# A change to a kernel

A Trainium2 kernel in raw Bass for eight cores. Each change is traced through the code before it is run; then its result is given, and at the end why.

## The inputs

From the reference program:

~~~python
D_MODEL = 1024
BATCH = 8
SEQ = 2048
DEPTH = 4
N_META = 16
EXPAND = 2
D_INNER = EXPAND * D_MODEL
POOL_WINDOWS = (2, 4, 8, 16)
N_POOL_GROUPS = len(POOL_WINDOWS)
POOL_GROUP = D_INNER // N_POOL_GROUPS
GLA_HEADS = 4
GLA_DK_TOTAL = D_INNER // 2
GLA_DK = GLA_DK_TOTAL // GLA_HEADS
GLA_DV = D_INNER // GLA_HEADS
GATE_RANK = 16
GATE_TAU = 16.0
CHUNK = 64
EPS = 1e-6
N_POOL_LAYERS = (DEPTH + 1) // 2
N_GLA_LAYERS = DEPTH // 2
GLA_IN = 2 * GLA_DK_TOTAL + 2 * D_INNER + GATE_RANK
kernel_name = "hybrid_pool_gla_meta_trunk"
def setup_inputs(seed: int = 0) -> dict:
    key = jax.random.key(seed)
    ks = jax.random.split(key, 16)
    f32 = jnp.float32
    nrm = lambda k, shape, s: jax.random.normal(k, shape, f32) * s
    return {
        "x": nrm(ks[0], (BATCH, SEQ, D_MODEL), 1.0),
        "meta": nrm(ks[1], (N_META, D_MODEL), 1.0),
        "final_norm": 1.0 + nrm(ks[2], (D_MODEL,), 0.02),
        "pool_norm": 1.0 + nrm(ks[3], (N_POOL_LAYERS, D_MODEL), 0.02),
        "pool_w_in": nrm(ks[4], (N_POOL_LAYERS, D_MODEL, 2 * D_INNER), D_MODEL ** -0.5),
        "pool_w_grp": nrm(ks[5], (N_POOL_LAYERS, N_POOL_GROUPS, POOL_GROUP, POOL_GROUP), POOL_GROUP ** -0.5),
        "pool_scale": 1.0 + nrm(ks[6], (N_POOL_LAYERS, D_INNER), 0.02),
        "pool_w_out": nrm(ks[7], (N_POOL_LAYERS, D_INNER, D_MODEL), D_INNER ** -0.5),
        "gla_norm": 1.0 + nrm(ks[8], (N_GLA_LAYERS, D_MODEL), 0.02),
        "gla_w_in": nrm(ks[9], (N_GLA_LAYERS, D_MODEL, GLA_IN), D_MODEL ** -0.5),
        "gla_w_gate2": nrm(ks[10], (N_GLA_LAYERS, GATE_RANK, GLA_DK_TOTAL), GATE_RANK ** -0.5),
        "gla_b_gate": nrm(ks[11], (N_GLA_LAYERS, GLA_DK_TOTAL), 0.1),
        "gla_head_norm": 1.0 + nrm(ks[12], (N_GLA_LAYERS, D_INNER), 0.02),
        "gla_w_out": nrm(ks[13], (N_GLA_LAYERS, D_INNER, D_MODEL), D_INNER ** -0.5),
    }
~~~

## The kernel

This version passes the check below. Parts that the changes do not touch are left out, as marked.

~~~python
from contextlib import ExitStack
import heapq
import numpy as np
import concourse.bass as bass
import concourse.mybir as mybir
from concourse.bass_utils import run_bass_kernel_spmd
F32 = mybir.dt.float32
BF16 = mybir.dt.bfloat16
AF = mybir.ActivationFunctionType
ALU = mybir.AluOpType
D = 1024
SEQ = 2048
NMETA = 16
L = SEQ + NMETA
NT = 17
DI = 2048
WINS = (2, 4, 8, 16)
EPS = 1e-6
ENGS = ("pe", "act", "dve", "pool", "sp")
class Buf:
    __slots__ = ("name", "lw", "rd", "psum", "lo", "hi", "phase", "over")
    def __init__(self, name, psum=False, lo=None, hi=None, phase=None):
        self.name = name
        self.lw = None
        self.rd = []
        self.psum = psum
        self.lo, self.hi, self.phase = lo, hi, phase
        self.over = []
class Op:
    __slots__ = ("i", "eng", "fn", "deps", "dur", "tail", "sem", "bytes", "idx", "semval", "done", "prio", "users", "nd", "vc", "start", "lat", "port", "boost")
class Prog:
    SEM = 120.0
    PE_SLACK = 200.0
    DMA_NS_PER_BYTE = 1.0 / 270.0
    DMA_FIX = 2200.0
    def __init__(self):
        self.ops = []
        self.dsems = {}
        self.boost = 0.0
    def _touch(self, op, reads, writes):
        deps = {}
        def need(o, raw):
            if o is None or o is op:
                return
            deps[o.i] = deps.get(o.i, False) or raw
# ... lines 46 to 69 left out
    def _new(self, eng, fn, reads, writes, dur, tail):
        op = Op()
        op.i = len(self.ops)
        op.eng, op.fn, op.dur, op.tail = eng, fn, dur, tail
        op.sem, op.bytes, op.lat, op.port, op.boost = None, 0, 0.0, False, self.boost
        op.prio = (op.i, op.i)
        self.ops.append(op)
        self._touch(op, reads, writes)
        return op
    def op(self, eng, fn, reads, writes, dur, tail=150.0, port=False):
        o = self._new(eng, fn, reads, writes, dur, tail)
        o.port = port
        return o
    def dma(self, queue, sem, fn, reads, writes, nbytes, lat=0.0):
        op = self._new(queue, fn, reads, writes, 570.0 if queue == "pool" else 60.0, 0.0)
        op.lat = lat
        op.sem, op.bytes = sem, nbytes
        self.dsems.setdefault(sem, 0)
        return op
# ... lines 89 to 103 left out
        def release(o):
            t = 0.0
            for d in o.deps:
                do = ops[d]
                lat = self.SEM + (self.PE_SLACK if o.eng == "pe" else 0.0)
                if do.eng == o.eng and do.sem is None:
                    lat = 0.0
                t = max(t, do.done + lat)
            heapq.heappush(future[o.eng], (t, o.prio, o.i))
# ... lines 113 to 232 left out
    def emit(self, nc, E):
        esem = {e: E(nc.semaphore("s_" + e)) for e in ENGS}
        dsem = {s: E(nc.semaphore("d_" + s)) for s in self.dsems}
        block = E(nc.Block())
        def replay(e, h):
            for waits, o in self.q[e]:
                for k, v in waits.items():
                    h.wait_ge(esem[k] if k in esem else dsem[k], v)
                ins = o.fn(h)
                if ins is None:
                    continue
                if o.sem is not None:
                    ins.then_inc(dsem[o.sem], 16)
                else:
                    ins.then_inc(esem[e], 1)
        @block.tensor
        def _(h):
            replay("pe", h)
        @block.scalar
        def _(h):
            replay("act", h)
        @block.vector
        def _(h):
            replay("dve", h)
        @block.gpsimd
        def _(h):
            replay("pool", h)
        @block.sync
        def _(h):
            replay("sp", h)
def host_consts():
    c = np.zeros((128, 512), np.float32)
    c[:, 320:336] = np.tile(np.concatenate([np.triu(np.ones((16, 16), np.float32)), np.zeros((16, 16), np.float32)]), (4, 1))
    c[:, 0:128] = c[:, 128:256] = np.triu(np.ones((128, 128), np.float32))
    inv = np.ones((4, 16), np.float32)
    for g, w in enumerate(WINS):
        for t in range(16):
            inv[g, t] = float(w) / min(t + 1, w)
    c[:, 256:320] = inv.reshape(1, 64)
    return c
BLOCKS = [([0, 1], 0, 144)] + [([2 * k, 2 * k + 1], 144 + 256 * (k - 1), 256) for k in range(1, 8)] + [([16], 1936, 128)]
NB = len(BLOCKS)
BOOST = 8000.0
LAZY = 4
LZ = (1,)
FT = NB - 2
FB = NB - 2
GROUPS = (1, 3, 2, 0)
LAG = {2: 2, 4: 2, 8: 4, 16: 4}
def tile_col0(i):
    return 0 if i == 0 else NMETA + (i - 1) * 128
def free_n(ap):
    n = 1
    for s in ap.shape[1:]:
        n *= s
    return n
def build(n_layers=4):
    nc = bass.Bass("TRN2", target_bir_lowering=False, dynamic_dma_scratch_size=4096)
    dt = lambda name, shape: nc.dram_tensor(name, shape, F32, kind="ExternalInput").ap()
# ... lines 292 to 298 left out
    out = nc.dram_tensor("out", [128, 8 * SEQ], F32, kind="ExternalOutput").ap()
    P = Prog()
    es = ExitStack()
    E = es.enter_context
    sb = lambda name, shape, dtype: E(nc.sbuf_tensor(name, shape, dtype))
    hS = sb("h", [128, 8 * L], F32)
    hB = [hS[:, 8 * c0:8 * (c0 + n)].rearrange("p (k n) -> p k n", k=8) for _, c0, n in BLOCKS]
    hnT = sb("hnT", [128, 8, L], BF16)
    Wt = [[sb("W%d%d" % (s, p), [128, 4096], BF16) for p in range(4)] for s in range(2)]
# ... lines 308 to 315 left out
    gT = sb("gT", [128, 40], F32)
    epsc = sb("epsc", [128, 1], F32)
    Wglr = sb("Wglr", [128, 8, 32], BF16)
    wg2 = sb("wg2", [128, 512], BF16)
# ... lines 320 to 323 left out
    PS = [E(nc.psum_tensor("ps%d" % i, [128, 512], F32)) for i in range(8)]
    bank = [Buf("bank%d" % i, psum=True) for i in range(8)]
    hb = [Buf("h%d" % i) for i in range(NB)]
    hnTb = [Buf("hnT%d" % i) for i in range(NT)]
    Wb = [[[Buf("W%d%d%d" % (s, p, q)) for q in range(4)] for p in range(4)] for s in range(2)]
    b_vec, b_gT = Buf("vec"), Buf("gT")
    b_glrT = [Buf("glrT%d" % i) for i in range(NB)]
    b_wglr, b_wg2 = Buf("wglr"), [Buf("wg2a"), Buf("wg2b")]
    b_sqA = Buf("sqA")
    b_sqh_, b_sql_ = [Buf("sqh0"), Buf("sqh1")], [Buf("sql0"), Buf("sql1")]
    plan = [
        ("Eq", 0, F32, [128, 2, 256]), ("Ek", 2048, F32, [128, 2, 256]),
        ("qe0", 4096, BF16, [128, 2, 256]), ("qe1", 5120, BF16, [128, 2, 256]),
        ("ke0", 6144, BF16, [128, 2, 256]), ("ke1", 7168, BF16, [128, 2, 256]),
        ("kd0", 8192, BF16, [128, 2, 2, 128]), ("kd1", 9216, BF16, [128, 2, 2, 128]),
        ("vb0", 10240, BF16, [128, 512]), ("vb1", 11264, BF16, [128, 512]), ("vb2", 12288, BF16, [128, 512]),
        ("el0", 13312, F32, [128, 2, 2]), ("el1", 13344, F32, [128, 2, 2]),
        ("el2", 13376, F32, [128, 2, 2]), ("el3", 13408, F32, [128, 2, 2]),
        ("U0", 13440, F32, [128, 4, 272]), ("S0", 13440, F32, [128, 512]), ("S1", 15488, F32, [128, 512]),
        ("SB", 17792, F32, [128, 4, 272]), ("la", 17792, F32, [128, 2, 256]), ("Sb00", 19840, BF16, [128, 512]), ("Sb01", 20864, BF16, [128, 512]),
        ("sg0", 22144, F32, [128, 2, 256]), ("gs0", 22144, F32, [128, 2, 256]),
        ("sg1", 24192, F32, [128, 2, 256]), ("gs1", 24192, F32, [128, 2, 256]),
        ("Y0", 26240, BF16, [128, 4, 256]), ("sz0", 26240, BF16, [128, 4, 256]),
        ("Y1", 28288, BF16, [128, 4, 256]), ("sz1", 28288, BF16, [128, 4, 256]),
        ("Y2", 30336, BF16, [128, 4, 256]), ("sz2", 30336, BF16, [128, 4, 256]),
        ("U1", 32384, F32, [128, 4, 272]), ("onesf", 0, F32, [128, 128]), ("sqT", 22144, F32, [128, 8, 128]), ("yt", 32384, F32, [128, 4, 256]),
        ("SA", 36736, F32, [128, 4, 272]), ("o2", 36736, BF16, [128, 4, 128]), ("o2s", 37760, F32, [128, 2, 128]),
        ("rs", 38784, F32, [128, 256]), ("os", 39808, BF16, [128, 256]), ("am0", 40320, BF16, [128, 256]),
        ("am1", 41088, BF16, [128, 256]), ("Sb10", 41600, BF16, [128, 512]), ("Sb11", 42624, BF16, [128, 512]),
    ]
    ARENA = 43648
    arena = sb("arena", [128, ARENA // 4], F32)
    base = nc.sbuf_base - ARENA
    A, T = {}, {}
    for name, lo, dtype, shape in plan:
        size = (2 if dtype == BF16 else 4) * int(np.prod(shape[1:]))
        T[name] = nc.alloc_sbuf_tensor_at(name, shape, dtype, offset=base + lo)
        b = Buf(name, lo=lo, hi=lo + size)
        for c in A.values():
            if b.lo < c.hi and c.lo < b.hi:
                b.over.append(c)
                c.over.append(b)
        A[name] = b
    def mm(reads, writes, lst, side=1):
        dur = 0.0
        for o_, l_, r_, st, sp_ in lst:
            dur += max(28.0, (free_n(r_) / 2.4 + 2.5) / side)
        def fn(e):
            ins = None
            for o_, l_, r_, st, sp_ in lst:
                ins = e.matmul(o_, lhsT=l_, rhs=r_, start=st, stop=sp_)
            return ins
        P.op("pe", fn, reads, writes, dur, 170.0)
    def act(reads, writes, out_, in_, func, scale=1.0, bias=0.0, psum=False):
        dur = free_n(in_) / 1.2 + (165.0 if psum else 200.0)
        for v in (scale, bias):
            if not isinstance(v, float):
                dur += 93.0
        kw = {}
        if not (isinstance(bias, float) and bias == 0.0):
            kw["bias"] = bias
        return P.op("act", lambda e: e.activation(out=out_, in_=in_, func=func, scale=scale, **kw), reads, writes, dur, 60.0)
    def dve_dur(n):
        return n / 0.96 + 150.0
    def stt(reads, writes, out_, a, s, b, op0, op1):
        P.op("dve", lambda e: e.scalar_tensor_tensor(out=out_, in0=a, scalar=s, in1=b, op0=op0, op1=op1),
             reads, writes, dve_dur(free_n(out_)) + (0.0 if isinstance(s, float) else 55.0), 40.0, not any(b_.psum for b_ in reads))
    def tt(eng, reads, writes, out_, a, b, op):
        n = free_n(out_)
        P.op(eng, lambda e: e.tensor_tensor(out=out_, in0=a, in1=b, op=op), reads, writes,
             dve_dur(n) if eng == "dve" else n * 1.95 + 180.0, 60.0, not any(b_.psum for b_ in reads))
    def copy(eng, reads, writes, out_, a):
        n = free_n(out_)
        P.op(eng, lambda e: e.tensor_copy(out=out_, in_=a), reads, writes,
             dve_dur(n) if eng == "dve" else n * 1.0 + 190.0, 60.0, eng == "pool")
    def dma(queue, sem, out_, in_, reads, writes, nbytes):
        P.dma(queue, sem, lambda q: q.dma_start(out=out_, in_=in_), reads, writes, nbytes)
    b_tri, b_iw, b_seg, b_kem, b_mtri = Buf("tri"), Buf("iw"), Buf("seg"), Buf("kem"), Buf("mtri")
    b_ones, b_eps, b_nb = Buf("ones"), Buf("eps"), Buf("nb")
    P.op("dve", lambda e: e.memset(ones[:], 1.0), [], [b_ones], 100.0)
    P.op("dve", lambda e: e.memset(epsc[:], EPS), [], [b_eps], 100.0)
    P.op("pool", lambda e: e.memset(kem[:], 0.0), [], [b_kem], 300.0)
    P.op("pool", lambda e: e.memset(seg[:], 1.0), [], [b_seg], 600.0)
    P.op("pool", lambda e: e.memset(seg[:, :].rearrange("p (s m) -> p s m", s=4)[:, :, 0:1], 0.0), [], [b_seg], 200.0)
    def warm(k):
        mm([b_ones], [bank[0]], [(PS[0][:, 0:128], ones[:], ones[:], True, True) for _ in range(k)])
    pscale = lambda j, c: vec[:, 16 * j + c:16 * j + c + 1]
    hnorm = lambda j, c: vec[:, 32 + 16 * j + c:32 + 16 * j + c + 1]
    def load_x(bi):
        tiles, c0, n = BLOCKS[bi]
        dma("pool", "x%d" % bi, hS[:, 8 * c0:8 * (c0 + n)], x[:, 8 * c0:8 * (c0 + n)], [], [hb[bi]], 128 * 8 * n * 4)
    units = [(li, u) for li in range(n_layers) for u in range(4)]
    def wload(ui, p, c0, c1, dst, name, bufs, after=None):
        op = P.dma("pool", name, lambda q: q.dma_start(out=dst, in_=wpack[ui][:, c0:c1]), [], bufs, 128 * (c1 - c0) * 4)
        if after is not None:
            op.deps[after.i] = True
        return op
    wg_at = {}
    pend = []
    def last_pe():
        return next(o for o in reversed(P.ops) if o.eng == "pe")
    def quarter(ui, p, c, q, dq=None):
        s = ui % 2
        d = q if dq is None else dq
        def go():
            wload(ui, p, c, c + 1024, Wt[s][p][:, 1024 * d:1024 * d + 1024], "W%d%d%d" % (s, p, d), [Wb[s][p][d]], last_pe())
        pend.append((ui, go))
    def pump(k):
        for _ in range(min(k, len(pend))):
            pend.pop(0)[1]()
    def load_unit(ui):
        if ui >= len(units):
            return
        li, u = units[ui]
        s = ui % 2
        W = Wt[s]
        if li % 2 == 0:
            if ui == 0:
                wg_at[ui] = (Wt[1][2][:, 2048:4096], Wb[1][2][2:4])
                load_x(0)
                load_x(1)
                wload(ui, 2, 0, 2048, wg_at[ui][0], "Wg", Wb[1][2][2:4])
                def piece(p, q):
                    wload(ui, p, 4096 * p + 2048 * q, 4096 * p + 2048 * q + 2048, W[p][:, 2048 * q:2048 * q + 2048],
                          "Wi%d%d" % (p, q), Wb[s][p][2 * q:2 * q + 2])
                piece(3, 0)
                piece(3, 1)
                load_x(2)
                piece(1, 0)
                piece(1, 1)
                load_x(3)
                wload(ui, 2, 8192, 12288, W[2][:], "Wi2", Wb[s][2])
                for i in range(4, NB):
                    load_x(i)
            else:
                wg_at[ui] = (W[2][:, 0:2048], Wb[s][2][0:2])
                for q in range(4):
                    quarter(ui, 3, 12288 + 1024 * q, q)
                for q in range(2):
                    quarter(ui, 2, 1024 * q, q)
                for q in range(4):
                    quarter(ui, 1, 4096 + 1024 * q, q)
        else:
            for p in range(4):
                for q in range(4):
                    quarter(ui, p, 4096 * p + 1024 * q, q)
    later = []
    def defer(k, fn):
        later.append([k, fn])
    def slot():
        due = []
        for it in later:
            it[0] -= 1
            if it[0] <= 0:
                due.append(it)
        for it in due:
            later.remove(it)
        for it in due:
            it[1]()
    rot = [0]
    projs = [(0, 1, 2, 3)]
    def proj_bank():
        b = projs[0][rot[0] % len(projs[0])]
        rot[0] += 1
        return b
    orot = [0]
    outs = [(4, 5, 6)]
    def out_bank():
        b = outs[0][orot[0] % len(outs[0])]
        orot[0] += 1
        return b
    statb = [7]
    def fold(ui, part):
        s = ui % 2
        W = Wt[s]
# ... lines 499 to 513 left out
    def fold_later(ui):
        if ui < len(units) and units[ui][0] % 2 == 0:
            for part in range(4):
                defer(part + 1, lambda part=part: fold(ui, part))
    def norm1(bi, eng="pool", after=None, direct=False):
        tiles, c0, n = BLOCKS[bi]
        hts = [hnTb[t_] for t_ in tiles]
# ... lines 521 to 540 left out
    def norm2(li, bi):
        tiles, c0, n = BLOCKS[bi]
        hts = [hnTb[t_] for t_ in tiles]
        k_ = bi % 2
# ... lines 545 to 565 left out
        else:
            a0 = max(c0, NMETA)
            o0 = a0 - c0
            for kc in range(8):
                stt([hb[bi], b_rb, b_gT], [halves[bi][kc // 4] if bi >= FT else hb[bi]], hB[bi][:, kc, o0:n], hB[bi][:, kc, o0:n], gT[:, 32 + kc:33 + kc], r[:, o0:n],
                    ALU.mult, ALU.mult)
                if bi >= FT and kc % 4 == 3:
                    dma("sp", "out%d%d" % (bi, kc // 4), out[:, 8 * (a0 - NMETA):8 * (c0 + n - NMETA)].rearrange("p (k n) -> p k n", k=8)[:, kc - 3:kc + 1, :],
                        hB[bi][:, kc - 3:kc + 1, o0:n], [halves[bi][kc // 4]], [], 128 * 4 * n * 4)
            ov = out[:, 8 * (a0 - NMETA):8 * (c0 + n - NMETA)].rearrange("p (k n) -> p k n", k=8)
            if bi < FT:
                dma("sp", "out%d" % (bi % 4), ov, hB[bi][:, :, o0:n], [hb[bi]], [], 128 * 8 * n * 4)
    def glr_block(bi):
        tiles, c0, n = BLOCKS[bi]
        b = proj_bank() if statb[0] is None else statb[0]
        mm([hnTb[t_] for t_ in tiles] + [b_wglr], [bank[b]],
           [(PS[b][32 * q:32 * q + 32, 0:n], Wglr[:, 2 * q + e_, :], hnT[:, 2 * q + e_, c0:c0 + n], e_ == 0, e_ == 1)
            for e_ in range(2) for q in range(4)], 2)
        act([bank[b]], [b_glrT[bi]], glrT[:, c0:c0 + n], PS[b][:, 0:n], AF.Copy, psum=True)
    def lazy(li, step, second):
        bi = LAZY + step - second
        if li - 1 not in LZ or not LAZY <= bi < NB:
            return
        if second:
            norm2(li, bi)
        else:
            norm1(bi)
    def after_block(li, bi):
        if li in LZ and bi >= LAZY:
            return
        norm1(bi, "pool", None, li == n_layers - 1 and bi >= FB)
        def rest():
            norm2(li + 1 if li + 1 < n_layers else 4, bi)
            if li + 1 < n_layers and (li + 1) % 2 == 1:
                defer(2, lambda: glr_block(bi))
        defer(3, rest)
    def gla_consts(j):
        dma("pool", "wglr", Wglr[:, :, :], wglrp[j].rearrange("p (kc n) -> p kc n", kc=8), [hb[NB - 1]], [b_wglr], 128 * 8 * 32 * 4)
        for hd in range(2):
            load_wg2(j, hd)
    def load_wg2(j, hd):
        k = hd % 2
        dma("pool", "wg2%d" % k, wg2[:, k * 256:(k + 1) * 256], wg2p[j][:, hd * 256:(hd + 1) * 256], [b_wglr], [b_wg2[k]], 128 * 1024)
    def resid(bi, Wo, wb, y, yb, lo):
        tiles, c0, n = BLOCKS[bi]
        w = n - lo
        for g in range(4):
            b = out_bank()
            po = PS[b][:, 0:2 * w].rearrange("p (f m) -> p f m", f=2)
            mm([yb] + wb, [bank[b]],
               [(po[:, f, :], Wo[:, kc, (2 * g + f) * 128:(2 * g + f + 1) * 128], y[:, kc, lo:n], kc == 0, kc == 3)
                for f in range(2) for kc in range(4)])
            hh = hB[bi][:, 2 * g:2 * g + 2, lo:n]
            tt("dve", [bank[b], hb[bi]], [hb[bi]], hh, hh, po, ALU.add)
    def pool_layer(li, ui0):
        j = li // 2
        projs[0] = (0, 1, 2, 3)
        outs[0] = (4, 5, 6)
        statb[0] = 7
        for gi in range(4):
            ui = ui0 + gi
            u = GROUPS[gi]
            w = WINS[u]
            s = ui % 2
            W = Wt[s]
            Wc = W[0][:, :].rearrange("p (kc n) -> p kc n", kc=8)
            Wz = W[1][:, :].rearrange("p (k kc n) -> p k kc n", k=2, kc=8)
            Wo = W[2][:, :].rearrange("p (oc n) -> p oc n", oc=4)
            def pool_block(bi, gi=gi, ui=ui, s=s, Wo=Wo, w=w, u=u, Wc=Wc, Wz=Wz):
                tiles, c0, n = BLOCKS[bi]
                rd = [hnTb[t_] for t_ in tiles]
                Un = "U%d" % ((gi * NB + bi) % 2)
                Uo = "U%d" % ((gi * NB + bi + 1) % 2)
                Yn = "Y%d" % ((gi * NB + bi) % 3)
                U, Up, Y = T[Un], T[Uo], T[Yn]
                def zproj(ks=(0, 1)):
                    for k in ks:
                        b = proj_bank()
                        pz = PS[b][:, 0:2 * n].rearrange("p (f m) -> p f m", f=2)
                        mm(rd + Wb[s][1][2 * k:2 * k + 2], [bank[b]],
                           [(pz[:, f, :], Wz[:, k, kc, f * 128:(f + 1) * 128], hnT[:, kc, c0:c0 + n], kc == 0, kc == 7)
                            for f in range(2) for kc in range(8)])
                        sg = T["sg%d" % k]
                        sgb = A["sg%d" % k]
                        act([bank[b]], [sgb], sg[:, :, 0:n], pz, AF.Exp, scale=-1.0, psum=True)
                        act([sgb], [sgb], sg[:, :, 0:n], sg[:, :, 0:n], AF.Ln, bias=1.0)
                        act([sgb], [sgb], sg[:, :, 0:n], sg[:, :, 0:n], AF.Exp, scale=-1.0)
                        tt("dve", [bank[b], sgb], [A[Yn]], Y[:, 2 * k:2 * k + 2, 0:n], pz, sg[:, :, 0:n], ALU.mult)
                def uproj(ks=(0, 1)):
                    if 0 not in ks:
                        pass
                    elif bi == 0:
                        P.op("pool", lambda e, U=U: e.memset(U[:, :, 0:16], 0.0), [], [A[Un]], 200.0)
                    else:
                        pn = BLOCKS[bi - 1][2]
                        copy("pool", [A[Uo]], [A[Un]], U[:, :, 0:16], Up[:, :, pn:pn + 16])
                    for k in ks:
                        b = proj_bank()
                        pu = PS[b][:, 0:2 * n].rearrange("p (f m) -> p f m", f=2)
                        mm(rd + Wb[s][0], [bank[b]],
                           [(pu[:, f, :], Wc[:, kc, (2 * k + f) * 128:(2 * k + f + 1) * 128], hnT[:, kc, c0:c0 + n], kc == 0, kc == 7)
                            for f in range(2) for kc in range(8)])
                        for f in range(2):
                            act([bank[b], b_vec], [A[Un]], U[:, 2 * k + f, 16:16 + n], pu[:, f, :], AF.Copy,
                                scale=pscale(j, u * 4 + 2 * k + f), psum=True)
                def chain():
                    def finish():
                        resid(bi, Wo, Wb[s][2], Y, A[Yn], 0)
                        if gi == 3:
                            after_block(li, bi)
                        if bi == NB - 1:
                            load_unit(ui + 2)
                    e_ = 16 + n
                    steps = {2: [], 4: [("SA", "U", 14, 1), ("SB", "SA", 16, 2)],
                             8: [("SA", "U", 10, 1), ("SB", "SA", 12, 2), ("SA", "SB", 16, 4)],
                             16: [("SA", "U", 2, 1), ("SB", "SA", 4, 2), ("SA", "SB", 8, 4), ("SB", "SA", 16, 8)]}[w]
                    fin = None
                    for dst, src, a, d in steps:
                        sn = Un if src == "U" else src
                        tt("pool", [A[sn]], [A[dst]], T[dst][:, :, a:e_], T[sn][:, :, a:e_], T[sn][:, :, a - d:e_ - d], ALU.add)
                        fin = dst
                    if w == 2:
                        fin = "SA" if bi % 2 else "SB"
                        tt("pool", [A[Un]], [A[fin]], T[fin][:, :, 16:e_], U[:, :, 15:e_ - 1], U[:, :, 16:e_], ALU.subtract)
                        if bi == 0:
                            P.op("pool", lambda e, fin=fin: e.memset(T[fin][:, :, 16:17], 0.0), [], [A[fin]], 200.0)
                        F = T[fin]
                        stt([A[fin], A[Yn]], [A[Yn]], Y[:, :, 0:n], F[:, :, 16:e_], 0.5, Y[:, :, 0:n], ALU.mult, ALU.mult)
                        defer(LAG[w], finish)
                        return
                    F = T[fin]
                    if bi == 0:
                        iw = invw[:, u * 16:u * 16 + 16].unsqueeze(1).to_broadcast([128, 4, 16])
                        tt("dve", [A[fin], b_iw], [A[fin]], F[:, :, 16:32], F[:, :, 16:32], iw, ALU.mult)
                    stt([A[fin], A[Un]], [A[fin]], F[:, :, 16:e_], F[:, :, 16:e_], 1.0 / w, U[:, :, 16:e_], ALU.mult, ALU.subtract)
                    tt("dve", [A[fin], A[Yn]], [A[Yn]], Y[:, :, 0:n], F[:, :, 16:e_], Y[:, :, 0:n], ALU.mult)
                    defer(LAG[w], finish)
                return zproj, uproj, chain
            if li == 0 and gi == 0:
                norm1(0, "dve")
                norm2(0, 0)
                warm(130)
                norm1(1, "dve")
                norm2(0, 1)
                for part in range(4):
# ... lines 711 to 713 left out
            for bi, (zproj, uproj, chain) in enumerate(parts):
# ... lines 715 to 748 left out
                    fold_later(ui + 1)
                if gi == 1 and bi == 0 and li + 1 < n_layers:
                    gla_consts((li + 1) // 2)
    kds = [[[Buf("kd%d%d%d" % (p_, dc, i_)) for i_ in range(2)] for dc in range(2)] for p_ in range(2)]
    def gla_layer(li, ui0):
        j = li // 2
        last = li == n_layers - 1
        steps = [(hd, bi) for hd in range(4) for bi in range(NB)]
        NS = len(steps)
        la, Eq, Ek = T["la"], T["Eq"], T["Ek"]
        prev_el = [None]
        b_kds = kds
        def offs_of(bi):
            tiles, c0, n = BLOCKS[bi]
            return [(t_, tile_col0(t_) - c0, NMETA if t_ == 0 else 128) for t_ in tiles]
        def weights(hd):
            s = (ui0 + hd) % 2
            W = Wt[s]
            return s, [W[0][:, 0:2048].rearrange("p (kc n) -> p kc n", kc=8), W[0][:, 2048:4096].rearrange("p (kc n) -> p kc n", kc=8),
                       W[1][:, :].rearrange("p (kc n) -> p kc n", kc=8), W[2][:, :].rearrange("p (kc n) -> p kc n", kc=8),
                       W[3][:, :].rearrange("p (oc n) -> p oc n", oc=4)]
        def gates(k_):
            if k_ >= NS:
                return
            hd, bi = steps[k_]
            tiles, c0, n = BLOCKS[bi]
            el, b_el = T["el%d" % (k_ % 4)], A["el%d" % (k_ % 4)]
            gb = proj_bank()
            pg = PS[gb][:, 0:2 * n].rearrange("p (f m) -> p f m", f=2)
            mm([b_glrT[bi], b_wg2[hd % 2]], [bank[gb]],
               [(pg[:, dc, :], wg2[:, (hd % 2) * 256 + dc * 128:(hd % 2) * 256 + (dc + 1) * 128], glrT[:, c0:c0 + n], True, True)
                for dc in range(2)])
            for dc in range(2):
                act([bank[gb], b_nb], [A["la"]], la[:, dc, 0:n], pg[:, dc, :], AF.Exp, scale=-1.0,
                    bias=nbias[:, j * 8 + hd * 2 + dc:j * 8 + hd * 2 + dc + 1], psum=True)
            act([A["la"]], [A["la"]], la[:, :, 0:n], la[:, :, 0:n], AF.Ln, bias=1.0)
            if n == 256:
                P.op("dve", lambda e: e.tensor_tensor_scan(
                    out=Eq[:, :, :].rearrange("p a b -> p (a b)"), data0=seg[:, :], data1=la[:, :, :].rearrange("p a b -> p (a b)"),
                    initial=0.0, op0=ALU.mult, op1=ALU.add), [A["la"], b_seg], [A["Eq"]], 512 * 2 / 0.96 + 154.0, 40.0, True)
            else:
                for dc in range(2):
                    for t_, o, m in offs_of(bi):
                        P.op("dve", lambda e, dc=dc, o=o, m=m: e.tensor_tensor_scan(
                            out=Eq[:, dc, o:o + m], data0=ones[:, 0:m], data1=la[:, dc, o:o + m], initial=0.0, op0=ALU.mult, op1=ALU.add),
                            [A["la"], b_ones], [A["Eq"]], m * 2 / 0.96 + 154.0, 40.0, True)
            act([A["Eq"]], [A["Ek"]], Ek[:, :, 0:n], Eq[:, :, 0:n], AF.Exp, scale=1.0 / 16)
            act([A["Eq"]], [A["Eq"]], Eq[:, :, 0:n], Eq[:, :, 0:n], AF.Exp, scale=-1.0 / 16)
            for k, (t_, o, m) in enumerate(offs_of(bi)):
                copy("pool", [A["Eq"]], [b_el], el[:, :, k:k + 1], Eq[:, :, o + m - 1:o + m])
            if bi == NB - 1 and hd < 2:
                load_wg2(j, hd + 2)
        def qk(k_, which):
            if k_ >= NS:
                return
            hd, bi = steps[k_]
            s, (Wq, Wk, Wv, Wz, Wo) = weights(hd)
            tiles, c0, n = BLOCKS[bi]
            par = k_ % 2
            rd = [hnTb[t_] for t_ in tiles]
            qe, ke, kd = T["qe%d" % par], T["ke%d" % par], T["kd%d" % par]
            b_qe, b_ke = A["qe%d" % par], A["ke%d" % par]
            for dst, bd, Wm in (((ke, b_ke, Wk),), ((qe, b_qe, Wq),))[which]:
                b = proj_bank()
                pq = PS[b][:, 0:2 * n].rearrange("p (f m) -> p f m", f=2)
                mm(rd + Wb[s][0], [bank[b]],
                   [(pq[:, dc, :], Wm[:, kc, dc * 128:(dc + 1) * 128], hnT[:, kc, c0:c0 + n], kc == 0, kc == 7)
                    for dc in range(2) for kc in range(8)])
                if dst is qe:
                    stt([bank[b], A["Eq"]], [bd], qe[:, :, 0:n], pq, 0.0625, Eq[:, :, 0:n], ALU.mult, ALU.mult)
                else:
                    tt("dve", [bank[b], A["Ek"]], [bd], ke[:, :, 0:n], pq, Ek[:, :, 0:n], ALU.mult)
                    for dc in range(2):
                        if n == 256:
                            P.dma("sp", "kd%d%d" % (par, dc), lambda q, dc=dc: q.dma_start_transpose(out=kd[:, dc, :, :], in_=ke[:, dc, :]),
                                  [b_ke], b_kds[par][dc], 65536, 1000.0)
                        elif n == 144:
                            if dc == 0:
                                copy("pool", [b_ke], [b_kem], kem[:, :, :, 0:16], ke[:, :, 0:16].unsqueeze(2).to_broadcast([128, 2, 4, 16]))
                            for i_, src in enumerate((kem[:, dc, :, :].rearrange("p a b -> p (a b)"), ke[:, dc, 16:144])):
                                P.dma("sp", "kd%d%d%d" % (par, dc, i_), lambda q, dc=dc, i_=i_, src=src: q.dma_start_transpose(
                                    out=kd[:, dc, i_:i_ + 1, :], in_=src),
                                    [b_kem if i_ == 0 else b_ke], [b_kds[par][dc][i_]], 32768, 1000.0)
        def v(k_):
            hd, bi = steps[k_]
            s, (Wq, Wk, Wv, Wz, Wo) = weights(hd)
            tiles, c0, n = BLOCKS[bi]
            rd = [hnTb[t_] for t_ in tiles]
            for t_, o, m in offs_of(bi):
                b = proj_bank()
                vn = "vb%d" % (t_ % 3)
                if t_ == 0:
                    mm(rd + Wb[s][1], [bank[b]],
                       [(PS[b][32 * q:32 * q + 32, :], hnT[:, 2 * q + e_, 0:32], Wv[:, 2 * q + e_, :], e_ == 0, e_ == 1)
                        for e_ in range(2) for q in range(4)], 4)
                else:
                    mm(rd + Wb[s][1], [bank[b]],
                       [(PS[b][:, :], hnT[:, kc, c0 + o:c0 + o + 128], Wv[:, kc, :], kc == 0, kc == 7) for kc in range(8)])
                act([bank[b]], [A[vn]], T[vn][:, :], PS[b][:, :], AF.Copy, psum=True)
        def z(k_):
            hd, bi = steps[k_]
            s, (Wq, Wk, Wv, Wz, Wo) = weights(hd)
            tiles, c0, n = BLOCKS[bi]
            rd = [hnTb[t_] for t_ in tiles]
            sz, b_sz = T["sz%d" % (k_ % 3)], A["sz%d" % (k_ % 3)]
            for k in range(2):
                b = proj_bank()
                pz = PS[b][:, 0:2 * n].rearrange("p (f m) -> p f m", f=2)
                mm(rd + Wb[s][2], [bank[b]],
                   [(pz[:, f, :], Wz[:, kc, (2 * k + f) * 128:(2 * k + f + 1) * 128], hnT[:, kc, c0:c0 + n], kc == 0, kc == 7)
                    for f in range(2) for kc in range(8)])
                gs, gsb = T["gs%d" % k], A["gs%d" % k]
                act([bank[b]], [gsb], gs[:, :, 0:n], pz, AF.Exp, scale=-1.0, psum=True)
                act([gsb], [gsb], gs[:, :, 0:n], gs[:, :, 0:n], AF.Ln, bias=1.0)
                act([gsb], [gsb], gs[:, :, 0:n], gs[:, :, 0:n], AF.Exp, scale=-1.0)
                for f in range(2):
                    stt([bank[b], gsb, b_vec], [b_sz], sz[:, 2 * k + f, 0:n], pz[:, f, :], hnorm(j, hd * 4 + 2 * k + f), gs[:, f, 0:n],
                        ALU.mult, ALU.mult)
        def att(k_):
            hd, bi = steps[k_]
            tiles, c0, n = BLOCKS[bi]
            par = k_ % 2
            qe, ke, am, b_am = T["qe%d" % par], T["ke%d" % par], T["am%d" % par], A["am%d" % par]
            todo = [x for x in offs_of(bi) if not (last and x[0] == 0)]
            lhs = lambda t_, o, dc: kem[:, dc, :, :].rearrange("p a b -> p (a b)") if t_ == 0 else ke[:, dc, o:o + 128]
            mm([A["ke%d" % par], A["qe%d" % par]] + ([b_kem] if bi == 0 else []), [bank[3]],
               [(PS[3][:, o:o + m], lhs(t_, o, dc), qe[:, dc, o:o + m], dc == 0, dc == 1) for t_, o, m in todo for dc in range(2)])
            if n == 256:
                tt("dve", [bank[3], b_tri], [b_am], am[:, 0:n], PS[3][:, 0:n], tri[:, 0:n], ALU.mult)
            else:
                for t_, o, m in todo:
                    mk, b_mk = (mtri, b_mtri) if t_ == 0 else (tri, b_tri)
                    tt("dve", [bank[3], b_mk], [b_am], am[:, o:o + m], PS[3][:, o:o + m], mk[:, 0:m], ALU.mult)
        def core(k_, k):
            hd, bi = steps[k_]
            t_, o, m = offs_of(bi)[k]
            par = k_ % 2
            qe, am = T["qe%d" % par], T["am%d" % par]
            b_qe, b_am = A["qe%d" % par], A["am%d" % par]
            sz, b_sz = T["sz%d" % (k_ % 3)], A["sz%d" % (k_ % 3)]
            vn = "vb%d" % (t_ % 3)
            vb = T[vn]
            yt, o2, o2s, os = T["yt"], T["o2"], T["o2s"], T["os"]
            if not (last and t_ == 0):
                po = PS[5][:, 0:4 * m].rearrange("p (f m) -> p f m", f=4)
                lst = []
                sn = ["Sb%d%d" % ((t_ + 1) % 2, dc) for dc in range(2)]
                for ec in range(4):
                    lst.append((po[:, ec, :], vb[:, ec * 128:(ec + 1) * 128], am[:, o:o + m], True, t_ == 0))
                    if t_ > 0:
                        for dc in range(2):
                            lst.append((po[:, ec, :], T[sn[dc]][:, ec * 128:(ec + 1) * 128], qe[:, dc, o:o + m], False, dc == 1))
                mm([A[vn], b_am, b_qe] + ([A[x] for x in sn] if t_ > 0 else []), [bank[5]], lst)
                act([bank[5]], [A["o2"]], o2[:, :, 0:m], po, AF.Square, psum=True)
                tt("dve", [bank[5], b_sz], [A["yt"]], yt[:, :, o:o + m], po, sz[:, :, o:o + m], ALU.mult)
                if not (last and hd == 3 and bi >= FT):
                    tt("pool", [A["o2"]], [A["o2s"]], o2s[:, :, 0:m], o2[:, 0:2, 0:m], o2[:, 2:4, 0:m], ALU.add)
                    tt("pool", [A["o2s"]], [A["os"]], os[:, o:o + m], o2s[:, 0, 0:m], o2s[:, 1, 0:m], ALU.add)
        def rowsum(k_, k):
            hd, bi = steps[k_]
            t_, o, m = offs_of(bi)[k]
            mm([A["o2"], b_ones], [bank[3]], [(PS[3][:, o:o + m], ones[:], T["o2"][:, ec, 0:m], ec == 0, ec == 3) for ec in range(4)])
        def kv(k_, k):
            hd, bi = steps[k_]
            t_, o, m = offs_of(bi)[k]
            if t_ == NT - 1:
                return
            par = k_ % 2
            kd = T["kd%d" % par]
            el, b_el = T["el%d" % (k_ % 4)], A["el%d" % (k_ % 4)]
            vn = "vb%d" % (t_ % 3)
            vb = T[vn]
            for dc in range(2):
                b = out_bank()
                S, b_S = T["S%d" % dc], A["S%d" % dc]
                sn = "Sb%d%d" % (t_ % 2, dc)
                mm([b_kds[par][dc][k], A[vn]], [bank[b]], [(PS[b][:, :], kd[:, dc, k, :], vb[:, :], True, True)])
                if t_ == 0:
                    copy("dve", [bank[b]], [b_S], S[:, :], PS[b][:, :])
                else:
                    pe_, pk_, pb_ = prev_el[0]
                    stt([bank[b], b_S, pb_], [b_S], S[:, :], S[:, :], pe_[:, dc, pk_:pk_ + 1], PS[b][:, :], ALU.mult, ALU.add)
                act([b_S, b_el], [A[sn]], T[sn][:, :], S[:, :], AF.Copy, scale=el[:, dc, k:k + 1])
            prev_el[0] = (el, k, b_el)
        def scale(k_):
            hd, bi = steps[k_]
            tiles, c0, n = BLOCKS[bi]
            lo = NMETA if last and bi == 0 else 0
            sz, b_sz = T["sz%d" % (k_ % 3)], A["sz%d" % (k_ % 3)]
            yt, os, rs = T["yt"], T["os"], T["rs"]
            direct = last and hd == 3 and bi >= FT
            if direct:
                rowsum(k_, len(tiles) - 1)
            else:
                mm([A["os"], b_ones], [bank[3]], [(PS[3][:, lo:n], ones[:], os[:, lo:n], True, True)])
            act([bank[3], b_eps], [A["rs"]], rs[:, lo:n], PS[3][:, lo:n], AF.Ln, scale=1.0 / 512, bias=epsc[:, 0:1], psum=True)
            act([A["rs"]], [A["rs"]], rs[:, lo:n], rs[:, lo:n], AF.Exp, scale=-0.5)
            tt("dve" if direct and bi == NB - 1 else "pool", [A["yt"], A["rs"]], [b_sz], sz[:, :, lo:n], yt[:, :, lo:n],
               rs[:, lo:n].unsqueeze(1).to_broadcast([128, 4, n - lo]), ALU.mult)
        gates(0)
        qk(0, 0)
        slot()
        qk(0, 1)
        gates(1)
        slot()
        projs[0] = (0, 1, 2, 4)
        outs[0] = (6, 7)
        statb[0] = None if last else 3
        for k_, (hd, bi) in enumerate(steps):
            ui = ui0 + hd
            nt = len(BLOCKS[bi][0])
            z(k_)
            slot()
            if hd == 0:
                lazy(li, bi, 1)
                lazy(li, bi, 0)
            att(k_)
            v(k_)
            kv(k_, 0)
            slot()
            core(k_, 0)
            qk(k_ + 1, 0)
            if nt > 1:
                kv(k_, 1)
                if last and hd == 3 and bi >= FT:
                    rowsum(k_, 0)
            qk(k_ + 1, 1)
            slot()
            if nt > 1:
                core(k_, 1)
            gates(k_ + 2)
            defer(1, lambda k_=k_: scale(k_))
            def finish(k_=k_, hd=hd, bi=bi, ui=ui):
                s, (Wq, Wk, Wv, Wz, Wo) = weights(hd)
                resid(bi, Wo, Wb[s][3], T["sz%d" % (k_ % 3)], A["sz%d" % (k_ % 3)], NMETA if last and bi == 0 else 0)
                if hd == 3:
                    after_block(li, bi)
                if bi == NB - 1:
                    load_unit(ui + 2)
            defer(2, finish)
            if last and k_ == NS - 1:
                P.op("dve", lambda e: e.memset(T["onesf"][:], 1.0), [], [A["onesf"]], 150.0)
            pump(2)
            if bi == 4:
                assert len([x for x in pend if x[0] == ui + 1]) <= 8
                fold_later(ui + 1)
            if bi == NB - 1:
                assert not pend
    P.op("act", lambda e: e.activation(out=epsc[:], in_=epsc[:], func=AF.Copy), [b_eps], [b_eps], 100.0)
    dma("sp", "gT", gT[:], gainT[:, :], [], [b_gT], 20480)
    dma("sp", "vec", vec[:], vecp[:, :], [], [b_vec], 40960)
    dma("sp", "cst3", invw[:], cst[:, 256:320], [], [b_iw], 32768)
    warm(140)
    load_unit(0)
    dma("pool", "cst2", tri[:], cst[:, 0:256], [hb[NB - 1]], [b_tri], 131072)
    dma("pool", "cst4", mtri[:], cst[:, 320:336], [hb[NB - 1]], [b_mtri], 8192)
    P.op("dve", lambda e: e.tensor_scalar(out=nbias[:], in0=vec[:, 64:80], scalar1=-1.0, scalar2=None, op0=ALU.mult),
         [b_vec, hb[3]], [b_nb], 100.0)
    load_unit(1)
    for li in range(n_layers):
# ... lines 1009 to 1020 left out
    tail.sem, tail.fn = None, (lambda e: None)
    P.q["sp"].append((fin, tail))
    P.emit(nc, E)
    es.close()
    build.prog = P
    return nc
_NC_CACHE = {}
def prep_inputs(x, meta, final_norm, pool_norm, pool_w_in, pool_w_grp, pool_scale, pool_w_out,
# ... lines 1029 to 1034 left out
    for li in range(4):
        j = li // 2
        for gi in range(4):
            W = wp[4 * li + gi]
# ... lines 1039 to 1076 left out
def tokens_of(o):
    parts = []
    for _, c0, n in BLOCKS:
        a, b = max(c0, NMETA) - NMETA, c0 + n - NMETA
        parts.append(o[:, 8 * a:8 * b].reshape(128, 8, b - a))
    return np.concatenate(parts, axis=2).transpose(2, 1, 0).reshape(SEQ, D)
def kernel(x, meta, final_norm, pool_norm, pool_w_in, pool_w_grp, pool_scale, pool_w_out,
           gla_norm, gla_w_in, gla_w_gate2, gla_b_gate, gla_head_norm, gla_w_out, _n_layers=4, _cores=8):
    shared, xr = prep_inputs(x, meta, final_norm, pool_norm, pool_w_in, pool_w_grp, pool_scale, pool_w_out,
                             gla_norm, gla_w_in, gla_w_gate2, gla_b_gate, gla_head_norm, gla_w_out)
    if _n_layers not in _NC_CACHE:
        _NC_CACHE[_n_layers] = build(_n_layers)
    nc = _NC_CACHE[_n_layers]
    in_maps = [dict(shared, x=xr[b]) for b in range(_cores)]
    res = run_bass_kernel_spmd(nc, in_maps, core_ids=list(range(_cores)))
    return np.stack([tokens_of(res.results[b]["out"]) for b in range(_cores)], axis=0)
~~~

## The check

Each version is built for the chip and then run in the instruction-level simulator with its race detector on. The run must end, and the outputs must be finite and agree with the reference within bounds. A version can fail by a data race, a semaphore race, a deadlock, NaN or inf, wrong values, a read of memory that it has not written, or a refusal by the build. The simulator fills memory that was never written with NaN and refuses most reads of bytes that still belong to an earlier tile.

## Change 1, to the kernel above

~~~diff
--- before.py
+++ after.py
@@ -349,7 +349,12 @@
         ("U1", 32384, F32, [128, 4, 272]), ("onesf", 0, F32, [128, 128]), ("sqT", 22144, F32, [128, 8, 128]), ("yt", 32384, F32, [128, 4, 256]),
         ("SA", 36736, F32, [128, 4, 272]), ("o2", 36736, BF16, [128, 4, 128]), ("o2s", 37760, F32, [128, 2, 128]),
         ("rs", 38784, F32, [128, 256]), ("os", 39808, BF16, [128, 256]), ("am0", 40320, BF16, [128, 256]),
-        ("am1", 41088, BF16, [128, 256]), ("Sb10", 41600, BF16, [128, 512]), ("Sb11", 42624, BF16, [128, 512]),
+        ("am1", 41088, BF16, [128, 256]),
+        ("gs2", 32384, F32, [128, 2, 256]), ("gs3", 34432, F32, [128, 2, 256]),
+        ("sq0", 36736, BF16, [128, 512]), ("y0", 37760, BF16, [128, 512]), ("y1", 38784, BF16, [128, 512]),
+        ("st0", 40832, F32, [128, 1]), ("st1", 40864, F32, [128, 1]),
+        ("yT00", 26240, BF16, [128, 4, 128]), ("yT01", 27264, BF16, [128, 4, 128]), ("yT10", 28288, BF16, [128, 4, 128]),
+        ("yT11", 29312, BF16, [128, 4, 128]), ("yT20", 30336, BF16, [128, 4, 128]), ("yT21", 31360, BF16, [128, 4, 128]), ("Sb10", 41600, BF16, [128, 512]), ("Sb11", 42624, BF16, [128, 512]),
     ]
     ARENA = 43648
     arena = sb("arena", [128, ARENA // 4], F32)
@@ -364,6 +369,7 @@
                 b.over.append(c)
                 c.over.append(b)
         A[name] = b
+    yTT = [nc.alloc_sbuf_tensor_at("yTT%d" % i, [128, 2, 4, 128], BF16, offset=base + 26240 + 2048 * i) for i in range(3)]
     def mm(reads, writes, lst, side=1):
         dur = 0.0
         for o_, l_, r_, st, sp_ in lst:
@@ -612,8 +618,8 @@
         for g in range(4):
             b = out_bank()
             po = PS[b][:, 0:2 * w].rearrange("p (f m) -> p f m", f=2)
-            mm([yb] + wb, [bank[b]],
-               [(po[:, f, :], Wo[:, kc, (2 * g + f) * 128:(2 * g + f + 1) * 128], y[:, kc, lo:n], kc == 0, kc == 3)
+            mm(yb + wb, [bank[b]],
+               [(po[:, f, :], Wo[:, kc, (2 * g + f) * 128:(2 * g + f + 1) * 128], y(kc), kc == 0, kc == 3)
                 for f in range(2) for kc in range(4)])
             hh = hB[bi][:, 2 * g:2 * g + 2, lo:n]
             tt("dve", [bank[b], hb[bi]], [hb[bi]], hh, hh, po, ALU.add)
@@ -670,7 +676,7 @@
                                 scale=pscale(j, u * 4 + 2 * k + f), psum=True)
                 def chain():
                     def finish():
-                        resid(bi, Wo, Wb[s][2], Y, A[Yn], 0)
+                        resid(bi, Wo, Wb[s][2], lambda kc: Y[:, kc, 0:n], [A[Yn]], 0)
                         if gi == 3:
                             after_block(li, bi)
                         if bi == NB - 1:
@@ -761,6 +767,8 @@
         def offs_of(bi):
             tiles, c0, n = BLOCKS[bi]
             return [(t_, tile_col0(t_) - c0, NMETA if t_ == 0 else 128) for t_ in tiles]
+        def tok(bi):
+            return BLOCKS[bi][2] == 256
         def weights(hd):
             s = (ui0 + hd) % 2
             W = Wt[s]
@@ -850,6 +858,18 @@
             s, (Wq, Wk, Wv, Wz, Wo) = weights(hd)
             tiles, c0, n = BLOCKS[bi]
             rd = [hnTb[t_] for t_ in tiles]
+            if tok(bi):
+                for k in range(2):
+                    b = proj_bank()
+                    o = 128 * k
+                    mm(rd + Wb[s][2], [bank[b]], [(PS[b][:, :], hnT[:, kc, c0 + o:c0 + o + 128], Wz[:, kc, :], kc == 0, kc == 7) for kc in range(8)])
+                    gn = "gs%d" % (2 * ((bi + 1) % 2) + k)
+                    gs, gsb = T[gn][:, :, :].rearrange("p a b -> p (a b)"), A[gn]
+                    act([bank[b]], [gsb], gs, PS[b][:, :], AF.Exp, scale=-1.0, psum=True)
+                    act([gsb], [gsb], gs, gs, AF.Ln, bias=1.0)
+                    act([gsb], [gsb], gs, gs, AF.Exp, scale=-1.0)
+                    tt("dve", [bank[b], gsb], [gsb], gs, PS[b][:, :], gs, ALU.mult)
+                return
             sz, b_sz = T["sz%d" % (k_ % 3)], A["sz%d" % (k_ % 3)]
             for k in range(2):
                 b = proj_bank()
@@ -861,9 +881,7 @@
                 act([bank[b]], [gsb], gs[:, :, 0:n], pz, AF.Exp, scale=-1.0, psum=True)
                 act([gsb], [gsb], gs[:, :, 0:n], gs[:, :, 0:n], AF.Ln, bias=1.0)
                 act([gsb], [gsb], gs[:, :, 0:n], gs[:, :, 0:n], AF.Exp, scale=-1.0)
-                for f in range(2):
-                    stt([bank[b], gsb, b_vec], [b_sz], sz[:, 2 * k + f, 0:n], pz[:, f, :], hnorm(j, hd * 4 + 2 * k + f), gs[:, f, 0:n],
-                        ALU.mult, ALU.mult)
+                tt("dve", [bank[b], gsb], [b_sz], sz[:, 2 * k:2 * k + 2, 0:n], pz, gs[:, :, 0:n], ALU.mult)
         def att(k_):
             hd, bi = steps[k_]
             tiles, c0, n = BLOCKS[bi]
@@ -889,6 +907,22 @@
             vn = "vb%d" % (t_ % 3)
             vb = T[vn]
             yt, o2, o2s, os = T["yt"], T["o2"], T["o2s"], T["os"]
+            if tok(bi):
+                sn = ["Sb%d%d" % ((t_ + 1) % 2, dc) for dc in range(2)]
+                mm([A[vn], b_am, b_qe] + [A[x] for x in sn], [bank[5]],
+                   [(PS[5][:, :], am[:, o:o + 128], vb[:, :], True, False)]
+                   + [(PS[5][:, :], qe[:, dc, o:o + 128], T[sn[dc]][:, :], False, dc == 1) for dc in range(2)])
+                st, b_st = T["st%d" % k], A["st%d" % k]
+                P.op("act", lambda e: e.activation(out=T["sq0"][:], in_=PS[5][:, :], func=AF.Square, accum_out=st[:, 0:1]),
+                     [bank[5]], [A["sq0"], b_st], 620.0, 60.0)
+                act([b_st, b_eps], [b_st], st[:, 0:1], st[:, 0:1], AF.Ln, scale=1.0 / 512, bias=epsc[:, 0:1])
+                act([b_st], [b_st], st[:, 0:1], st[:, 0:1], AF.Exp, scale=-0.5)
+                gn = "gs%d" % (2 * ((bi + 1) % 2) + k)
+                y, b_y = T["y%d" % k], A["y%d" % k]
+                stt([bank[5], b_st, A[gn]], [b_y], y[:, :], PS[5][:, :], st[:, 0:1], T[gn][:, :, :].rearrange("p a b -> p (a b)"), ALU.mult, ALU.mult)
+                yn = "yT%d%d" % (k_ % 3, k)
+                P.dma("sp", yn, lambda q: q.dma_start_transpose(out=T[yn][:, :, :], in_=y[:, :]), [b_y], [A[yn]], 131072, 200.0)
+                return
             if not (last and t_ == 0):
                 po = PS[5][:, 0:4 * m].rearrange("p (f m) -> p f m", f=4)
                 lst = []
@@ -932,6 +966,8 @@
             prev_el[0] = (el, k, b_el)
         def scale(k_):
             hd, bi = steps[k_]
+            if tok(bi):
+                return
             tiles, c0, n = BLOCKS[bi]
             lo = NMETA if last and bi == 0 else 0
             sz, b_sz = T["sz%d" % (k_ % 3)], A["sz%d" % (k_ % 3)]
@@ -958,6 +994,12 @@
             ui = ui0 + hd
             nt = len(BLOCKS[bi][0])
             z(k_)
+            if bi == 0:
+                s = ui % 2
+                for q in range(4):
+                    wo = Wt[s][3][:, 1024 * q:1024 * q + 1024]
+                    P.op("dve", lambda e, wo=wo, q=q, hd=hd: e.tensor_scalar(out=wo, in0=wo, scalar1=hnorm(j, hd * 4 + q), scalar2=None, op0=ALU.mult),
+                         [Wb[s][3][q], b_vec], [Wb[s][3][q]], 450.0, 40.0)
             slot()
             if hd == 0:
                 lazy(li, bi, 1)
@@ -970,8 +1012,6 @@
             qk(k_ + 1, 0)
             if nt > 1:
                 kv(k_, 1)
-                if last and hd == 3 and bi >= FT:
-                    rowsum(k_, 0)
             qk(k_ + 1, 1)
             slot()
             if nt > 1:
@@ -980,12 +1020,18 @@
             defer(1, lambda k_=k_: scale(k_))
             def finish(k_=k_, hd=hd, bi=bi, ui=ui):
                 s, (Wq, Wk, Wv, Wz, Wo) = weights(hd)
-                resid(bi, Wo, Wb[s][3], T["sz%d" % (k_ % 3)], A["sz%d" % (k_ % 3)], NMETA if last and bi == 0 else 0)
+                n = BLOCKS[bi][2]
+                lo = NMETA if last and bi == 0 else 0
+                if tok(bi):
+                    resid(bi, Wo, Wb[s][3], lambda kc: yTT[k_ % 3][:, :, kc, :], [A["yT%d0" % (k_ % 3)], A["yT%d1" % (k_ % 3)]], 0)
+                else:
+                    sz = T["sz%d" % (k_ % 3)]
+                    resid(bi, Wo, Wb[s][3], lambda kc: sz[:, kc, lo:n], [A["sz%d" % (k_ % 3)]], lo)
                 if hd == 3:
                     after_block(li, bi)
                 if bi == NB - 1:
                     load_unit(ui + 2)
-            defer(2, finish)
+            defer(2 if tok(bi) else 2, finish)
             if last and k_ == NS - 1:
                 P.op("dve", lambda e: e.memset(T["onesf"][:], 1.0), [], [A["onesf"]], 150.0)
             pump(2)
~~~

### Trace

**Step 1, the hunks.**
- Plan: adds gs2/gs3, sq0, y0/y1, st0/st1 and yT00..yT21 in the arena, and moves Sb10/Sb11 in the text only.
- yTT: three untracked [128,2,4,128] BF16 views at 26240 + 2048*i.
- resid: takes `yb` as a list and `y` as a function of kc; the pool caller is adapted.
- tok(bi): true for blocks 1..7.
- z: token-major branch into gs0..gs3. The other branch drops hnorm and uses one `tt` per half.
- core: token-major branch with bank 5, sq0, st, y and a transposing DMA into yT.
- scale: returns at once for tok blocks.
- Step body: at bi == 0 a DVE in-place multiply of W[3] by hnorm. The `rowsum(k_, 0)` call is gone.
- finish: two operand forms. The defer count stays 2.

**Step 2, arena bytes.** ARENA does not grow. gs2 is 32384..34432 and gs3 34432..36480, inside U1 (to 36736) and yt (to 36480). sq0 is 36736..37760, the bytes of o2. y0 is 37760..38784 (o2s), y1 38784..39808 (rs). am0 is 512 bytes, 40320..40832, so st0 at 40832 and st1 at 40864 lie in the gap before am1 at 41088. yT00 26240, yT01 27264, up to yT21 31360..32384, exactly tile sz0..sz2. Each new name gets a Buf with `lo`/`hi`, and the overlap loop fills `over`. How `_touch` uses `over` is left out.

**Step 3, does yTT match the yT names?** yTT[i] has a k stride of 4*128*2 = 1024 bytes, so yTT[i][:,0] is yTi0 and yTT[i][:,1] is yTi1. The reader lists both `A["yT%d0"]` and `A["yT%d1"]`. The untracked view is covered.

**Step 4, token-major z.** `hnT[:, kc, c0+o:c0+o+128]` is a [128,128] stationary operand and `Wz[:, kc, :]` is [128,512] (4096/8). The output is 512 fp32, one bank, start at kc 0 and stop at kc 7. Result: [token, channel]. Exp(-z), Ln(1+.), Exp(-.) give the sigmoid, then multiplied by z in fp32. The one DVE operand in PSUM is `PS[b]`, which is legal.

**Step 5, does anything overwrite gs between z and core?** gs now stays live longer. bi=1 uses gs0/gs1, bi=2 gs2/gs3, bi=7 gs0/gs1.
- Step 1: z(1) writes gs0/gs1, the next slot runs scale(0), which reads yt at 32384. Different bytes.
- Step 2: z(2) writes gs2/gs3 over yt after scale(0) has been issued.
- Step 8: core writes yt; gs2/gs3 were last read by core of bi=6.
- Next head, bi=0: z writes gs0/gs1, then scale(8) reads yt, then core writes yt.

The remaining occupant is sqT, 22144..26240, over gs0/gs1. The `direct` argument of norm1 is true only for the last layer with bi >= 7. finish(7) runs at the second slot of step 8, where gs belongs to the non-tok branch and is consumed inside z. Whether norm1 or norm2 also uses sqT when `direct` is false is in left-out lines. Its [128,8,128] shape is too small for a 256-column block in one piece, and sqA/sqh/sql are separate Bufs outside the plan.

**Step 6, token-major core.** att forms [key, query] in bank 3, so lhsT=am with rhs=vb gives [query, channel]. lhsT=qe with rhs=Sb gives the state part over dc. The flags are (True, False), (False, False), (False, True): one group in bank 5, with one clearing start. Tiles in tok blocks are 2..15, so the earlier state exists: for t=2 the code reads Sb1x, written by kv of tile 1. kv(k_,0) for t=2 writes Sb0x, a different name; kv(k_,1) overwrites Sb1x only after core(k_,0) in program order.

**Step 7, the norm.** accum_out sums 512 squares along the free dim per token into fp32 st. Ln with scale 1/512 and eps, then Exp at -0.5, is the old formula. The Trainium skill on ScalarE's accumulator output says it adds the fp32 results along the free dim, which is the sum needed. It also warns, on the Vector engine page, that an accumulator result used by the next op on the same engine is stale without a wait. Here the first op declares `[A["sq0"], b_st]` as writes and the next declares b_st as read, so the edge is declared; turning it into a wait is in left-out lines. Bank 5 is declared by both ACT and DVE readers, as before.

**Step 8, the transpose.** in_ = y [128 tokens, 512] BF16, out = [128, 4, 128], the form already used for kd with 2 blocks. Block kc of out holds channel kc*128+p by token, the layout of sz. The skill requires a 2-byte dtype, a multiple of 16 partitions, 32-byte alignment and an SBUF destination. 26240, 27264, 37760 and 38784 are multiples of 32, and so is ARENA. All transposes issue from sp, so no second stream appears. 131072 bytes is right.

**Step 9, reuse of y, yT and their semaphores.** y0 is rewritten each step; the DMA reads it under b_y, so the next stt has a declared WAR. yT{k%3} returns after three steps. finish(k) was deferred by 2 and step k+1's second slot runs it, before core(k+3). Each yT semaphore has one DMA in flight, since the next write follows PE readers that waited for the previous one. Step 8 writes sz of k=8 (sz2), over yT of k=5, already consumed.

**Step 10, resid operand.** `yTT[..][:, :, kc, :]` is [128,2,128], 256 columns with a step of 512 elements between halves; the output `po[:, f, :]` is [128,256]. Element counts and order agree: columns 0..127 are the first tile. Dim 0 alone carries partitions. Whether the builder insists on equal rank for moving operand and output is not shown; the skill states no such hardware rule.

**Step 11, the Wo scaling.** Segment q of W[3] is oc = q, row p, and the scalar hnorm(j, hd*4+q) is that channel's. Are the quarters loaded by then? load_unit for the next unit runs in step 0 of the head at the latest; pump(2) over steps 0..8 issues up to 18 against 16, and `assert not pend` closes at bi 8. So for the next head all four W[3] loads precede. The multiply occurs once per head, at bi 0, before finish(0). The trailing resid of the previous head uses the other s. The late-bound names wo, q and hd are bound as lambda defaults; j is fixed per layer. Non-tok blocks lost hnorm in z, and get it from the same Wo.

**Step 12, removed rowsum.** It served only two-tile direct blocks, that is bi=7, now tok. For bi=8, `rowsum(k_, len(tiles) - 1)` is rowsum(k_, 0), still fed by o2 from core. rs and yt remain written for bi 0 and 8, and os too except in the direct block; with last and bi 0, lo=16 skips the unwritten meta columns.

**Step 13, weighing.** No printed line yields a fault. The riskiest access is the moving operand of resid through the untracked yTT view; its bytes are closed by `[A["yT%d0" % (k_ % 3)], A["yT%d1" % (k_ % 3)]]`. What remains open is an operand-shape check in the builder and the hidden use of sqT over live gs0/gs1. The forecast is that the version passes.

Verdict before the run: it passes the check (chance of passing: 85 in 100).

### Result

The version read memory that it had not written, or went out of bounds.

~~~text
RuntimeError: Attempt to read data for sbuf tensor yTT1_102 (id: 94) accessed memory that's potentially conflicting with
  - yT10_95 (line 365, 
~~~

## Trying a fix

The message, cut after "line 365", says that a read through `yTT1` met bytes held by `yT10`. The plan puts `yT10` at 28288, and `yTT[1]` starts at 26240 + 2048 = 28288, so `yTT[1][:, 0]` is exactly that tile. At k_ = 1, the first 256-column block, `core` lets the transposing DMA write `T[yn]`, and `finish` makes `resid` read `yTT[k_ % 3]`. Steps 3 and 13 covered the ordering through the Bufs, but the bytes belong to the tensor that wrote them. The change's write through one allocation and read through another set it off. A repair must use one tensor on both sides. Writing `yTT` suits, since `resid` needs both halves in one operand. The other new tiles are written and read by one name.

~~~diff
--- before.py
+++ after.py
@@ -922,5 +922,5 @@
                 stt([bank[5], b_st, A[gn]], [b_y], y[:, :], PS[5][:, :], st[:, 0:1], T[gn][:, :, :].rearrange("p a b -> p (a b)"), ALU.mult, ALU.mult)
                 yn = "yT%d%d" % (k_ % 3, k)
-                P.dma("sp", yn, lambda q: q.dma_start_transpose(out=T[yn][:, :, :], in_=y[:, :]), [b_y], [A[yn]], 131072, 200.0)
+                P.dma("sp", yn, lambda q: q.dma_start_transpose(out=yTT[k_ % 3][:, k, :, :], in_=y[:, :]), [b_y], [A[yn]], 131072, 200.0)
                 return
             if not (last and t_ == 0):
~~~

Each DMA now writes half k of the tensor that `resid` reads, at the same address as before, and the Bufs `yT10` and `yT11` still order both halves. The slice has the form already used for `kd[:, dc, :, :]`, and `k_` and `k` are fixed per call of `core`. No space or semaphore count changes. The rest of the token-major path ran little before the stop, so wrong values or a hidden hazard in the left-out lines remain possible. Chance of passing: 84 in 100.

The patched version passed the check.

The run confirms that no second fault in the check hid behind the refused read; the patched version was not run on a chip. The patch quiets the check by giving writer and reader one tensor: the addresses, the declared Bufs and the program's data flow stay as they were. It adds no order and gives up no overlap and no part of the change. The printed lines show no other place to mend. Of the other new tiles, `sq0` is only written and never read; the rest go by one name for both.

## Why change 1 failed

The deciding rule comes from the stated check and the message: most reads of bytes that still belong to another tensor are refused, this one among them, even if the data is there. Where both the write and the read of an old arena overlay are printed, they use one name, which fits their passing.

For this pair a chip would likely see no harm. The addresses and layout coincide, and the reader declares both yT Bufs, which the DMAs write.

The trace in hindsight. Step 3 went wrong. It computed that the two tensors share bytes and then closed with "The untracked view is covered." The Bufs that it cited order the read after the DMA, but they do not give `yTT` ownership of the bytes. Order was taken for ownership.

A search for writers of `yTT` in the printed code of the failing version finds none; the patched version supplies one. Step 13 picked the right access as the riskiest and closed it with the same Bufs, so its "No printed line yields a fault." is false.

Step 8 is incomplete. It found the offsets and ARENA to be multiples of 32, but the addresses also contain `nc.sbuf_base`, which it did not establish. The slot counts in step 9 and the gs parities in step 5 hold on recount.

To carry over. When a change adds a second tensor over the bytes of existing ones, look for a write under the very name that each read uses, with no write to those bytes under another name in between. A dependency edge on the other name orders the access but does not satisfy a checker that tracks ownership by tensor.
